# A change to a kernel

A Trainium2 kernel in raw Bass. Each change is traced through the code before it is run; then its result is given, and at the end why.

## The inputs

From the reference program:

~~~python
D_MODEL = 1024
BATCH = 1
SEQ = 256
DEPTH = 2
N_A = DEPTH // 2
N_B = DEPTH - N_A
CONV_WIDTH = 31
N_HEADS = 8
HEAD_DIM = 64
V_DIM = 2 * HEAD_DIM
QK_WIDTH = 2 * N_HEADS * HEAD_DIM
V_WIDTH = N_HEADS * V_DIM
N_BUCKETS = 32
MAX_DISTANCE = 128
Q_BLOCK = 128
N_EXPERTS = 16
N_GROUPS = 4
EXPERTS_PER_GROUP = N_EXPERTS // N_GROUPS
TOP_K = 2
D_EXPERT = 512
ALPHA = (2.0 * DEPTH) ** 0.25
BETA = (8.0 * DEPTH) ** -0.25
LN_EPS = 1e-5
DEPTH_2 = 1
ATTN_HEADS = 8
ATTN_KV_GROUPS = 2
IDX_HEADS = 4
IDX_DIM = 64
TOPK_MAX = 256
NUM_BUCKETS = 32
HGRN_HEADS = 4
HGRN_DIM = 128
HGRN_CHUNK = 64
CONV_W = 512
CONV_K = 3
D_FF = 4 * D_MODEL
ATTN_W = ATTN_HEADS * HEAD_DIM
KV_W = ATTN_KV_GROUPS * HEAD_DIM
HGRN_W = HGRN_HEADS * HGRN_DIM
N_BRANCH = 3
EPS = 1e-6
SPLITS = (ATTN_W, KV_W, KV_W,
          IDX_HEADS * IDX_DIM, IDX_DIM, IDX_HEADS,
          HGRN_W, HGRN_W, HGRN_W, HGRN_W,
          CONV_W, CONV_W, CONV_W,
          N_BRANCH * D_MODEL)
def setup_inputs(seed=0):
    out = dict(first_inputs(seed))
    for name, value in second_inputs(seed + 1).items():
        if name != "x":
            out[name + "_2"] = value
    return out
def setup_inputs(seed=0):
    import zlib
    import numpy as np
    out = dict(_drawn_inputs(seed))
    spreads = {}
    factors = {'b_subln_g': 2.743,
     'q_norm_g_2': 8.0,
     'k_norm_g_2': 8.0,
     'hgrn_norm_g_2': 8.0,
     'ln_mlp_g_2': 3.355}
    for name, (base, spread) in spreads.items():
        noise = np.random.default_rng([zlib.crc32(name.encode()), seed]).standard_normal(out[name].shape)
        drawn = base * np.exp(spread * noise) if base else spread * noise
        out[name] = __import__('jax').numpy.asarray(drawn.astype(out[name].dtype))
    for name, factor in factors.items():
        out[name] = (out[name] * factor).astype(out[name].dtype)
    return out
~~~

## The kernel

This version passes the check below. Parts that the changes do not touch are left out, as marked.

~~~python
from contextlib import ExitStack
import math
import concourse.bass as bass
from concourse import mybir
F32 = mybir.dt.float32
F32R = mybir.dt.float32r
I32 = mybir.dt.int32
ALU = mybir.AluOpType
ACT = mybir.ActivationFunctionType
AX = mybir.AxisListType.X
P = 128
D = 1024
T = 256
NT = T // P
KD = D // P
HALF = 512
RING = 3
BLK = 4096
LAYERS = 2
CONV = 31
DVE_CHUNKS = ((0, 1, 2, 3),)
PE_CHUNKS = (4, 5, 6, 7)
HEADS = 8
HD = 64
VD = 128
EXPERTS = 16
GROUPS = 4
PER_GROUP = EXPERTS // GROUPS
SLOTS = P
STEPS = GROUPS + 1
STEP_BLOCKS = 3 * PER_GROUP
ALPHA = (2.0 * LAYERS) ** 0.25
LN_EPS = 1e-5
RMS_EPS = 1e-6
LAMBDA_INIT = 0.8 - 0.6 * math.exp(-0.3 * 1)
MASKED = -1e30
TAKEN = -3e38
TOPK = min(256, T // 4)
IDX_HEADS = 4
HH = 4
CHUNK = 64
CW = 512
LEVELS = (2, 4, 8, 16, 32, 64, 128)
BIAS_LINE = 512
BETWEEN = {0: ("hg",), 1: ("gates", 0), 2: ("gates", 1), 3: ("gates", 2), 4: ("gates", 3), 5: ("gates", 4),
           6: ("gates", 5)}
C_AQ, C_AK, C_IQ, C_IK, C_HQ, C_HF, C_HI, C_HG, C_CB, C_CC, C_CH, C_GATES = (
    0, 512, 768, 1024, 1092, 1604, 2116, 2628, 3140, 3652, 4164, 4676)
IKW = C_HQ - C_IK
R_CLG, R_CLB, R_BDW, R_MIXG, R_MIXB, R_FFNG, R_FFNB, R_MIX2, R_MLP2, R_CW2 = (
    0, 8, 16, 24, 40, 56, 72, 88, 96, 104)
R_ROWS = 116
def program(nc, a, out):
    ctx = ExitStack()
    with ctx:
        def sb(name, shape, dt=F32):
            return ctx.enter_context(nc.sbuf_tensor(name, shape, dt))
        sems = {}
        def sem(name):
            if name not in sems:
                sems[name] = ctx.enter_context(nc.semaphore(name))
            return sems[name]
        ring = sb("ring", [P, RING, BLK])
        xtok = sb("xtok", [P, NT, D])
        res = sb("res", [P, NT, D])
        with nc.sbuf_tensor("rows0", [P, 2, D], F32) as rows0:
            pass
        mhT = sb("mhT", [P, 2, 4, T])
        mhT_hi, mhT_lo = (mhT[:, n, :, :] for n in range(2))
        rows = [rows0, sb("rows1", [P, 2, D])]
        ident = sb("ident", [P, P])
        ones = sb("ones", [P, P])
        mean_w = sb("mean_w", [P, P])
        earlier = sb("earlier", [P, P])
        iota = sb("iota", [P, SLOTS])
        lower_e = sb("lower_e", [P, PER_GROUP, PER_GROUP])
        first_g = sb("first_g", [P, GROUPS])
        index_g = sb("index_g", [P, GROUPS])
        pcol = sb("pcol", [P, R_ROWS])
        rw = sb("rw", [P, KD, EXPERTS])
        rbias = sb("rbias", [P, EXPERTS])
        eps_ln = sb("eps_ln", [P, 1])
        eps_rms = sb("eps_rms", [P, 1])
        lam = sb("lam", [P, 8])
        subg = sb("subg", [P, VD])
        qg = sb("qg", [P, HD])
        kg = sb("kg", [P, HD])
        hng = sb("hng", [P, VD])
        tables = sb("tables", [33, 2 * HEADS])
        stats = sb("stats", [P, NT, 2, 6])
        mv = sb("mv", [P, NT, 2])
        rstd = sb("rstd", [P, NT, 2])
        small = sb("small", [P, 448])
        ARENA = 17640
        arena = sb("arena", [P, ARENA])
        w_hi = [sb(f"w_hi{i}", [P, BLK // 2]) for i in range(2)]
        w_lo = [sb(f"w_lo{i}", [P, BLK // 2]) for i in range(2)]
        x_hi = sb("x_hi", [P, KD, T])
        x_lo = sb("x_lo", [P, KD, T])
        def carve(start):
            at = [start]
            def take(*shape):
                n = math.prod(shape)
                view = arena[:, at[0]:at[0] + n]
                at[0] += n
                assert at[0] <= ARENA, at[0]
                names = "abc"[:len(shape)]
                if len(shape) > 1:
                    view = view.rearrange(f"p ({' '.join(names)}) -> p {' '.join(names)}",
                                          **dict(zip(names, shape)))
                return view
# ... lines 112 to 140 left out
        NG = NT * GROUPS
# ... lines 142 to 167 left out
        A_AQ = take.at[0]
# ... lines 169 to 174 left out
        A_KA = take.at[0]
# ... lines 176 to 186 left out
        qe = zf
        def again(first, *shape):
            return carve(first)(*shape)
        relus = again(A_AQ, IDX_HEADS, T)
# ... lines 191 to 209 left out
        def tiny(*shape):
            n = math.prod(shape)
            v = small[:, at[0]:at[0] + n]
            at[0] += n
            assert at[0] <= small.shape[1], at[0]
            if len(shape) > 1:
                names = "abcd"[:len(shape)]
                v = v.rearrange(f"p ({' '.join(names)}) -> p {' '.join(names)}", **dict(zip(names, shape)))
            return v
# ... lines 219 to 252 left out
        lines = nc.dram_tensor("bias_lines", (2 * HEADS, BIAS_LINE), F32, kind="Internal")
        biases = nc.dram_tensor("biases", (P, 2, HEADS * T), F32, kind="Internal")
        banks = [ctx.enter_context(nc.psum_tensor(f"bank{i}", [P, HALF], F32)) for i in range(8)]
# ... lines 256 to 258 left out
        def use(label, b):
            uses[label] = (b, count[b], 0)
            count[b] += 1
        def use_loop(labels, times):
            per = [0] * 8
            for label, b in labels:
                per[b] += 1
            seen = [0] * 8
            for label, b in labels:
                uses[label] = (b, count[b] + seen[b], per[b])
                seen[b] += 1
            for b in range(8):
                count[b] += per[b] * times
        def nth(label, i):
            b, n, per = uses[label]
            return n + per * i if per else n
        def bank(label):
            return banks[uses[label][0]]
        def claim(pe, label, i=0):
            if uses[label][1] or uses[label][2]:
                pe.wait_ge(bank_free[uses[label][0]], nth(label, i))
        def ready(eng, label, i=0):
            eng.wait_ge(bank_ready[uses[label][0]], nth(label, i) + 1)
        def freed(eng, label, i=0):
            eng.wait_ge(bank_free[uses[label][0]], nth(label, i) + 1)
        def full(ins, label):
            ins.then_inc(bank_ready[uses[label][0]], 1)
        def free(ins, label):
            ins.then_inc(bank_free[uses[label][0]], 1)
        def use_transposes(name):
            for b in range(4):
                use((name, b), 4 + b)
# ... lines 291 to 309 left out
        def use_lin(label):
            use(label, lin[0] % 4)
            lin[0] += 1
# ... lines 313 to 343 left out
        units = [(qt, h) for qt in range(NT) for h in range(HEADS)]
# ... lines 345 to 412 left out
        slot_n, held = [0] * RING, [None] * RING
        def add(label, src, cols, read, per=0, slot=None):
            slot = len(order) % RING if slot is None else slot
            blocks[label] = dict(slot=slot, turn=slot_n[slot], before=held[slot], src=src, cols=cols, read=read, per=per)
            slot_n[slot] += 1
            held[slot] = (label, 0)
            order.append(label)
        def add_rounds(labels, times):
            for label in labels:
                slot_n[blocks[label]["slot"]] += times - 1
                held[blocks[label]["slot"]] = (label, times - 1)
        def wide(w, c0, n):
            return w[:, c0:c0 + n].rearrange("(k p) n -> p k n", p=P)
        def deep(w):
            return w.rearrange("(k p) n -> p k n", p=P)
# ... lines 428 to 433 left out
        MOE_ORDER = [("gate", 0), ("up", 0)]
# ... lines 435 to 438 left out
        def add_moe(l):
            per = STEP_BLOCKS // RING
            for kind, e in MOE_ORDER:
                if kind == "down":
                    read = ("y", l, 1) if e == PER_GROUP - 1 else ("down_read", l, e)
                else:
                    read = (kind, l, e)
                add((kind, l, e), None, D if kind == "down" else HALF, read, per)
            add_rounds([(kind, l, e) for kind, e in MOE_ORDER], STEPS)
# ... lines 448 to 474 left out
        MLP_ORDER = [("mu", 0), ("mu", 1), ("md", 0), ("md", 1)]
# ... lines 476 to 483 left out
        def add_splits(labels, times=1):
            for j, label in enumerate(labels):
                splits[label] = (n_splits[0] + j, len(labels) if times > 1 else 0)
                split_before[label] = ((labels[j - 1], 0), None) if j else (last_split[0], labels[-1])
            last_split[0] = (labels[-1], times - 1)
            n_splits[0] += len(labels) * times
        def nth_split(label, i=0):
            n, per = splits[label]
            return n + per * i if per else n
        def moe_splits(l):
            return [(kind, l, e) for e in range(PER_GROUP) for kind in ("gate", "up")]
# ... lines 495 to 503 left out
        def half_rows(label):
            return min(KD, BLK // blocks[label]["cols"]) // 2
        def ring_half(label, hb):
            b = blocks[label]
            n = half_rows(label) * b["cols"]
            return ring[:, b["slot"], hb * n:(hb + 1) * n]
        def part(which, label, hb):
            return which[hb][:, 0:half_rows(label) * blocks[label]["cols"]]
        def multiplied(eng, label, i):
            r = blocks[label]["read"]
            if r == "md_read":
                eng.wait_ge(sem("md_read"), 2 * i + label[1] + 1)
            else:
                ready(eng, r, i)
        def low(eng, ops, label, hb, i=0):
            eng.wait_ge(hi_made[hb], nth_split(label, i) + 1)
            first, later = split_before[label]
            if hb == 0 and first is not None:
                eng.wait_ge(lo0_read, nth_split(label, i))
            elif first is not None:
                if isinstance(i, int) and i == 0:
                    multiplied(eng, *first)
                elif later is not None:
                    multiplied(eng, later, i - 1)
                else:
                    multiplied(eng, first[0], i)
            ops.tensor_tensor(part(w_lo, label, hb).bitcast(F32R), ring_half(label, hb), part(w_hi, label, hb),
                              ALU.subtract).then_inc(lo_made[hb], 1)
        def skipped_splits(eng, sems_, l):
            for s_ in sems_:
                eng.wait_ge(s_, nth_split(("gate", l, 0), GROUPS))
                eng.sem_inc(s_, 2 * PER_GROUP)
        def block(label):
            b = blocks[label]
            w = ring[:, b["slot"], 0:BLK if b["cols"] != IKW else KD * IKW]
            return w.rearrange("p (k n) -> p k n", n=b["cols"])
        def landed(pe, label, i=0):
            b = blocks[label]
            pe.wait_ge(slot_landed[b["slot"]], 16 * (b["turn"] + 1) + 16 * b["per"] * i)
        def was_read(eng, label, i=0):
            r = blocks[label]["read"]
            if label in splits:
                eng.wait_ge(lo_made[1], nth_split(label, i) + 1)
            elif r[0] == "down_read":
                eng.wait_ge(sem(f"down_read{r[1]}"), (PER_GROUP - 1) * i + r[2] + 1)
            else:
                ready(eng, r, i)
        def spilled(eng, l):
            eng.wait_ge(sem(f"over_known{l}"), 1)
            return eng.value_load(over_group[l][0:1, 0:1], min_val=0, max_val=1)
        def skipped(eng, sems_, labels):
            for label in labels:
                last = (ready if sems_ is bank_ready else freed)
                last(eng, label, GROUPS - 1)
                eng.sem_inc(sems_[uses[label][0]], uses[label][2])
        blk = ctx.enter_context(nc.Block())
        def unit_heads(u):
            return 4 * (u // 2) + u % 2, 4 * (u // 2) + u % 2 + 2
        @blk.sync
        def _(sp):
            sp.dma_start(xtok[:], a["x"][0].rearrange("(t p) d -> p t d", p=P)).then_inc(sem("x_in"), 16)
            def load(label, src=None):
                b = blocks[label]
                sp.dma_start(block(label), b["src"] if src is None else src)\
                  .then_inc(slot_landed[b["slot"]], 16)
            def slot_free(label):
                if blocks[label]["before"] is not None:
                    was_read(sp, *blocks[label]["before"])
            def stream(first, last):
                for label in order[first:last]:
                    slot_free(label)
                    load(label)
            def load_expert(l, j, group):
                kind, e = MOE_ORDER[j]
                w = a[f"moe_w_{kind}"][l].rearrange("e (k p) n -> p e k n", p=P)
                load((kind, l, e), w[:, bass.ds(group * PER_GROUP + e, 1), :, :].rearrange("p e k n -> p (e k) n"))
# ... lines 580 to 584 left out
                def rest(i, group, following):
                    for j in range(RING, STEP_BLOCKS):
                        kind, e = MOE_ORDER[j - RING]
                        was_read(sp, (kind, l, e), i)
                        load_expert(l, j, group)
                    if following is None:
                        return
                    for j in range(RING):
                        kind, e = MOE_ORDER[j + STEP_BLOCKS - RING]
                        was_read(sp, (kind, l, e), i)
                        load_expert(l, j, following)
# ... lines 596 to 619 left out
            def load_mlp(m, i):
                kind, j = MLP_ORDER[m]
                if kind == "mu":
                    src = wmu[:, :, bass.ds(i * 2 + j, 1), :].rearrange("p k j n -> p k (j n)")
                else:
                    src = wmd[:, bass.ds(i * 2 + j, 1), :, :].rearrange("p j k n -> p (j k) n")
                load((kind, j), src)
# ... lines 627 to 638 left out
        def _(pool):
# ... lines 640 to 649 left out
            def par(dst, src, name):
                pool.dma_start(dst, src).then_inc(sem(name), 16)
# ... lines 652 to 690 left out
            def tok(n):
                r = rows[n % 2]
                pool.wait_ge(sem(f"rows{n}"), 32)
                pool.wait_ge(sem(f"ln{n}_xhat"), NT)
                gr = r[:, 0:1, :].broadcast_to([P, NT, D])
                br = r[:, 1:2, :].broadcast_to([P, NT, D])
                g.tensor_tensor(xtok[:], res[:], gr, ALU.mult).then_inc(sem(f"ln{n}_tok"), 1)
                pool.wait_ge(sem(f"ln{n}_tok"), 1)
                g.tensor_tensor(xtok[:], xtok[:], br, ALU.add).then_inc(sem(f"ln{n}_tok"), 1)
                if n + 2 < 2 * LAYERS:
                    pool.wait_ge(sem(f"ln{n}_tok"), 2)
                    load_rows(n + 2)
            def load_rows(n):
                l = n // 2
                gsrc, bsrc = (a["ln_mix_g"], a["ln_mix_b"]) if n % 2 == 0 else (a["ln_ffn_g"], a["ln_ffn_b"])
                for k, src in enumerate((gsrc, bsrc)):
                    pool.dma_start(rows[n % 2][:, k, :], src[l:l + 1, :].broadcast_to([P, D]))\
                        .then_inc(sem(f"rows{n}"), 16)
            def experts(l):
                def copy(i):
                    g.tensor_copy(xg, xg_all[:, :, bass.ds(i * SLOTS, SLOTS)]).then_inc(sem(f"xg{l}"), 1)
# ... lines 712 to 716 left out
                def next_copy(i):
                    pool.wait_ge(sem(f"xg_lo{l}"), i)
                    copy(i)
# ... lines 720 to 771 left out
        def _(act):
            s = nc.scalar
            def par(dst, src, name):
                act.dma_start(dst, src).then_inc(sem(name), 16)
            def chunks(v):
                return v.rearrange("l (c p) -> (l c) p", p=P)
            par(b1row[0:1, :], a["a_b_pw1"], "par_b1")
            def copy(dst, src):
                return s.activation(dst, src, ACT.Copy)
            def scaled(dst, src, c, gain, shift):
                if gain is None:
                    return copy(dst, src)
                if shift is None:
                    return s.activation(dst, src, ACT.Copy, scale=pcol[:, gain + c:gain + c + 1])
                return s.activation(dst, src, ACT.Identity, scale=pcol[:, gain + c:gain + c + 1],
                                    bias=pcol[:, shift + c:shift + c + 1])
            def router_T(name, gain, shift):
                for b in (0, 2):
                    ready(act, (name, b))
                    for c in (2 * b, 2 * b + 1):
                        last = scaled(router_x[:, c, :], bank((name, b))[:, c % 2 * T:c % 2 * T + T], c, gain, shift)
                    free(last, (name, b))
            def high_T(name, gain=None, shift=None):
                for b in range(4):
                    ready(act, (name, b))
                    for c in (2 * b, 2 * b + 1):
                        last = scaled(x_hi[:, c, :].bitcast(F32R), bank((name, b))[:, c % 2 * T:c % 2 * T + T], c, gain,
                                      shift)
                    last.then_inc(sem("x_hi"), 1)
            def high(label, hb, i=0):
                if hb == 0:
                    landed(act, label, i)
                if splits[label] != (0, 0):
                    act.wait_ge(hi_read[hb], nth_split(label, i))
                copy(part(w_hi, label, hb).bitcast(F32R), ring_half(label, hb)).then_inc(hi_made[hb], 1)
            def highs(label, i=0):
                for hb in range(2):
                    high(label, hb, i)
            def std(n, eps):
                for t in range(NT):
                    act.wait_ge(sem(f"{n}_var"), t + 1)
                    s.activation(rstd[:, t, 0:1], mv[:, t, 1:2], ACT.Sqrt, bias=eps[:]).then_inc(sem(f"{n}_std"), 1)
            high_T("x")
            highs(("pw1", "a", 0))
# ... lines 816 to 825 left out
            for half in range(2):
# ... lines 827 to 849 left out
                for b in range(1 + half):
# ... lines 851 to 853 left out
                    free(last, ("glu", half, b))
            def diagonals(j, first=False):
                for n, c in enumerate(PE_CHUNKS):
                    if not first:
                        act.wait_ge(sem(f"diag{n}_read"), j)
                    s.activation(diag[:, n, :], ident[:], ACT.Copy, scale=wdw[:, bass.ds(j * KD + c, 1)])\
                     .then_inc(sem(f"diag{n}"), 1)
# ... lines 861 to 870 left out
            def biases_by_query(table):
                for q in range(4):
                    ready(act, ("bias", table, q))
                    free(copy(shifted[:, table, q * HALF:(q + 1) * HALF], bank(("bias", table, q))[:]),
                         ("bias", table, q))
# ... lines 876 to 882 left out
            for c in range(KD):
                s.activation(conv[:, c, :], conv[:, c, :], ACT.Silu, scale=pcol[:, R_CLG + c:R_CLG + c + 1],
                             bias=pcol[:, R_CLB + c:R_CLB + c + 1]).then_inc(sem("conv_silu"), 1)
            for h in range(2):
                act.wait_ge(sem("conv_silu"), KD // 2 * (h + 1))
                c = slice(KD // 2 * h, KD // 2 * (h + 1))
                copy(x_hi[:, c, :].bitcast(F32R), conv[:, c, :]).then_inc(sem("conv_hi"), 1)
            biases_by_query(1)
            highs(("pw2", 1))
            def experts(l):
# ... lines 893 to 904 left out
                def step(i, following):
                    def hidden_T(e):
                        ready(act, ("hT", l, e), i)
                        free(copy(hxT[:, e % 2, :, :], bank(("hT", l, e))[:].rearrange("p (j n) -> p j n", j=4)),
                             ("hT", l, e))
# ... lines 910 to 956 left out
            def weights(u):
                qt, h = units[u]
                n = (qt + 1) * P
                act.wait_ge(sem("dmax"), u + 1)
                for m in range(2):
                    s.activation(prob[:, u % 2, m, 0:n], logit[:, u % 2, m, 0:n], ACT.Exp,
                                 bias=dneg[:, u % 2, m:m + 1], accum_out=dsum[:, u % 2, m:m + 1])\
                     .then_inc(sem("dexp"), 1)
            def weights_T(u):
                qt, h = units[u]
                ready(act, ("pT", u))
                free(copy(diffT[:, u % 2, 0:qt + 1, :],
                          bank(("pT", u))[:, 0:(qt + 1) * P].rearrange("p (k n) -> p k n", n=P)), ("pT", u))
# ... lines 970 to 985 left out
            def mean_square(n, arrived, of):
                for t in range(NT):
                    act.wait_ge(sem(arrived), of[t])
                    s.activation(res[:, t, :], xtok[:, t, :], ACT.Square, accum_out=mv[:, t, 0:1])\
                     .then_inc(sem(f"{n}_sq"), 1)
                for t in range(NT):
                    act.wait_ge(sem(f"{n}_sq"), t + 1)
                    s.activation(rstd[:, t, 0:1], mv[:, t, 0:1], ACT.Sqrt, scale=1.0 / D, bias=eps_rms[:])\
                     .then_inc(sem(f"{n}_std"), 1)
# ... lines 995 to 1004 left out
            act.wait_ge(sem("qk_ms"), 1)
            s.activation(qkstd, qkms, ACT.Sqrt, scale=1.0 / HD, bias=eps_rms[:]).then_inc(sem("qk_std"), 1)
            for n in range(4):
                ready(act, ("hf", n))
# ... lines 1009 to 1029 left out
            act.wait_ge(sem("hz"), 2)
            s.activation(ez, ez, ACT.Ln, bias=one1[:]).then_inc(sem("hz"), 1)
            s.activation(kk, zf, ACT.Sigmoid, scale=-1.0).then_inc(sem("hk"), 1)
            for qt in range(NT):
                n = (qt + 1) * P
                for b in range(2):
# ... lines 1036 to 1038 left out
                    for j in range(2):
                        last = s.activation(relus[:, 2 * j + b, 0:n], bank(("is", qt, b))[:, j * T:j * T + n], ACT.Relu)
                    free(last, ("is", qt, b))
            for name, dst, coming in (("cc", cc, "ch"), ("cb", cb, "hg")):
                high(coming, 0)
# ... lines 1044 to 1049 left out
            def weights2(qt, u):
                n = (qt + 1) * P
                k = qt * 4 + u
                act.wait_ge(sem("amax"), k + 1)
                for j in range(2):
                    s.activation(s2[:, u % 2, j, 0:n], s2[:, u % 2, j, 0:n], ACT.Exp,
                                 bias=aneg[:, u % 2, j:j + 1],
                                 accum_out=asum[:, qt, unit_heads(u)[j]:unit_heads(u)[j] + 1]).then_inc(sem("aexp"), 1)
            def weights2_T(qt, u):
                ready(act, ("p2T", qt, u, 0))
                free(copy(pT2[:, 0, 0:qt + 1, :],
                          bank(("p2T", qt, u, 0))[:, 0:(qt + 1) * P].rearrange("p (k n) -> p k n", n=P)),
                     ("p2T", qt, u, 0))
# ... lines 1063 to 1088 left out
            free(copy(att01, bank("lev01")[:].rearrange("p (h t) -> p h t", h=HH)), "lev01")
            for t in range(NT):
                act.wait_ge(sem("hms"), t + 1)
                s.activation(hstd[:, t, :], hms[:, t, :], ACT.Sqrt, scale=1.0 / VD, bias=eps_rms[:])\
                 .then_inc(sem("hstd"), 1)
            ready(act, ("yhT", 0))
            free(copy(yhT[:, 0:2, :], bank(("yhT", 0))[:].rearrange("p (c t) -> p c t", c=2)), ("yhT", 0))
            highs(("out", 0))
            high_T("mixed")
            highs(("out", 1))
            highs(("mu", 0), 0)
            mean_square("rm1", "mixed_in", (1, 2))
            high_T("rm1", R_MLP2)
            def mlp(i, following):
                def relu(j):
                    for t in range(NT):
                        ready(act, ("mu", j, t), i)
                        free(s.activation(mr[:, j, t, :], bank(("mu", j, t))[:], ACT.Relu), ("mu", j, t))
                def hidden_high(j):
                    for t in range(NT):
                        ready(act, ("mT", j, t), i)
                        copy(mhT_hi[:, :, t * P:(t + 1) * P].bitcast(F32R),
                             bank(("mT", j, t))[:].rearrange("p (c n) -> p c n", c=4)).then_inc(sem("mh_hi"), 1)
                highs(("mu", 1), i)
                relu(0)
                high(("md", 0), 0, i)
                hidden_high(0)
                high(("md", 0), 1, i)
                relu(1)
                high(("md", 1), 0, i)
                hidden_high(1)
                high(("md", 1), 1, i)
                if following:
                    highs(("mu", 0), i + 1)
            with act.Fori(0, 3) as i:
                mlp(i, True)
            mlp(3, False)
        CONSTS = 9
        NORMS = {"ln0": 0, "ln1": 1, "ln2": 2, "ln3": 3}
        @blk.tensor
        def _(pe):
            mm, tr = nc.tensor.matmul, nc.tensor.transpose
            def transposes(name, src):
                for b in range(4):
                    claim(pe, (name, b))
                    for c in (2 * b, 2 * b + 1):
                        for t in range(NT):
                            at = c % 2 * T + t * P
                            last = tr(bank((name, b))[:, at:at + P], src[:, t, c * P:(c + 1) * P], ident[:])
                    full(last, (name, b))
            def have_T(name):
                for b in range(4):
                    freed(pe, (name, b))
            def split_product(label, units, w_moves, xh=x_hi, xl=x_lo, i=0, bias=None, start=True, stop=True):
                rows_ = half_rows(label)
                for hb in range(2):
                    pe.wait_ge(lo_made[hb], nth_split(label, i) + 1)
                    wide_ = dict(n=blocks[label]["cols"])
                    wh, wl = (part(w, label, hb).rearrange("p (k n) -> p k n", **wide_).bitcast(F32R) for w in (w_hi, w_lo))
                    for u, (use_, cols, xs, ws) in enumerate(units):
                        if hb == 0 and start:
                            claim(pe, use_, i)
                        for n, (x_, w_) in enumerate(((xh, wh), (xl, wh), (xh, wl))):
                            for k in range(rows_):
                                xk = x_[:, hb * rows_ + k, xs].bitcast(F32R)
                                wk = w_[:, k, ws]
                                still, moving = (xk, wk) if w_moves else (wk, xk)
                                last = mm(bank(use_)[:, 0:cols], still, moving, start=start and (hb, n, k) == (0, 0, 0),
                                          stop=stop and (hb, n, k) == (1, 2, rows_ - 1) and bias is None)
                            if n == 1 and u == len(units) - 1:
                                last.then_inc(hi_read[hb], 1)
                        if hb == 0 and u == len(units) - 1:
                            last.then_inc(lo0_read, 1)
                        if hb:
                            if bias is not None:
                                last = mm(bank(use_)[:, 0:cols], ones[0:1, :], bias, start=False, stop=True)
                            if blocks[label]["read"] != "md_read":
                                full(last, use_)
                            elif u == len(units) - 1:
                                last.then_inc(sem("md_read"), 1)
            def linear_tok(name, label, cols=HALF, bias=None, i=0):
                whole = name if isinstance(name, tuple) else (name,)
                split_product(label, [((*whole, t), cols, slice(t * P, (t + 1) * P), slice(0, cols)) for t in range(NT)],
                              True, i=i, bias=bias)
            def linear_T(name, label, n0=0):
                split_product(label, [((name, n0 + n), T, slice(0, T), slice(n * P, (n + 1) * P)) for n in range(4)],
                              False)
            pe.wait_ge(sem("ident"), 1)
            pe.wait_ge(sem("x_in"), 16)
            transposes("x", xtok)
            def glu_T(half):
                pe.wait_ge(sem("glu"), (half + 1) * NT)
                for b in range(2):
                    claim(pe, ("glu", half, b))
                    for j in range(2):
                        c = 4 * half + 2 * b + j
                        for t in range(NT):
                            last = tr(bank(("glu", half, b))[:, j * T + t * P:j * T + (t + 1) * P],
                                      glu[:, t, c * P:(c + 1) * P], ident[:])
                    full(last, ("glu", half, b))
            def pw1(kind, half):
                c0 = (D if kind == "g" else 0) + half * HALF
                linear_tok(("pw1", kind, half), ("pw1", kind, half), bias=b1row[0:1, c0:c0 + HALF])
            have_T("x")
            pe.wait_ge(sem("c0"), 2)
# ... lines 1194 to 1213 left out
            def taps(j, start=False, stop=False):
                for n, c in enumerate(PE_CHUNKS):
                    pe.wait_ge(sem(f"diag{n}"), j + 1)
                    ins = mm(bank(("tap", c))[:, 0:T], diag[:, n, :], hpad[:, c, bass.ds(j, T)], start=start, stop=stop)
                    if stop:
                        full(ins, ("tap", c))
                    else:
                        ins.then_inc(sem(f"diag{n}_read"), 1)
# ... lines 1222 to 1225 left out
            taps(0, start=True)
            with pe.Fori(1, CONV - 1) as j:
                taps(j)
            taps(CONV - 1, stop=True)
# ... lines 1230 to 1233 left out
            def over_channels(name, src):
                claim(pe, name)
                for k in range(KD):
                    last = mm(bank(name)[:, 0:T], mean_w[:], src[:, k, :], start=k == 0, stop=k == KD - 1)
                full(last, name)
            def bias_lines(table):
                for q in range(4):
                    claim(pe, ("bias", table, q))
                    full(mm(bank(("bias", table, q))[:], reverse, shifted[:, table, q * HALF:(q + 1) * HALF],
                            start=True, stop=True), ("bias", table, q))
# ... lines 1244 to 1253 left out
            def norm_T(name):
                pe.wait_ge(sem(f"{name}_xhat"), NT)
                transposes(name, res)
                have_T(name)
            def experts(l):
# ... lines 1259 to 1304 left out
                def step(i):
                    def into(kind, e):
                        split_product((kind, l, e), [((kind, l, e), HALF, slice(0, P), slice(0, HALF))], True,
                                      xh=xg_hi, xl=xg_lo, i=i)
                    def hidden_T(e):
                        claim(pe, ("hT", l, e), i)
                        freed(pe, ("up", l, e), i)
                        for j in range(4):
                            last = tr(bank(("hT", l, e))[:, j * P:(j + 1) * P], hx[:, e % 2, j * P:(j + 1) * P], ident[:])
                        full(last, ("hT", l, e))
# ... lines 1315 to 1375 left out
            def scores(u):
                qt, h = units[u]
                claim(pe, ("s", u))
                n, d0 = (qt + 1) * P, h % 2 * HD
                for m in range(2):
                    c = m * 4 + h // 2
                    last = mm(bank(("s", u))[:, m * T:m * T + n], qT[d0:d0 + HD, c, qt * P:(qt + 1) * P],
                              kT[d0:d0 + HD, c, 0:n], start=True, stop=True)
                full(last, ("s", u))
# ... lines 1385 to 1418 left out
            def pieces(label, srcs):
                claim(pe, label)
                for j, src in enumerate(srcs):
                    for t in range(NT):
                        last = tr(bank(label)[:, j * T + t * P:j * T + (t + 1) * P], src(t), ident[:])
                full(last, label)
# ... lines 1425 to 1444 left out
            def scores2(k):
                qt, u = k // 4, k % 4
                n = (qt + 1) * P
                claim(pe, ("s2", qt, u))
                for j in range(2):
                    d0, c = u % 2 * HD, u // 2 * 2 + j
                    last = mm(bank(("s2", qt, u))[:, j * T:j * T + n], qaT[d0:d0 + HD, c, qt * P:(qt + 1) * P],
                              kaT[d0:d0 + HD, u // 2, 0:n], start=True, stop=True)
                full(last, ("s2", qt, u))
# ... lines 1454 to 1479 left out
            for b in range(2):
                pieces(("yaT", b), [lambda t, c=2 * b + j: yat[:, t, c * P:(c + 1) * P] for j in range(2)])
            for n in range(len(LEVELS) + 1):
                q_, k_ = (qh, kk) if n == 0 else (qe, ke)
# ... lines 1484 to 1490 left out
                if n in BETWEEN:
                    linear_tok(BETWEEN[n], BETWEEN[n] if len(BETWEEN[n]) > 1 else BETWEEN[n][0])
            claim(pe, "lev01")
            pe.wait_ge(sem("hqk"), len(LEVELS) + 2)
# ... lines 1495 to 1508 left out
            for b in range(2):
                pieces(("yhT", b), [lambda t, c=2 * b + j: yh[:, t, c * P:(c + 1) * P] for j in range(2)])
            for b in range(2):
                freed(pe, ("yaT", b))
                freed(pe, ("yhT", b))
            pe.wait_ge(sem("yc"), 1)
            for br, src in enumerate((yaT, yhT, ycT)):
                landed(pe, ("branch", br))
                for t in range(NT):
                    for h in range(2):
                        claim(pe, ("branch", br, t, h))
                        for k in range(4):
                            last = mm(bank(("branch", br, t, h))[:], src[:, k, t * P:(t + 1) * P],
                                      block(("branch", br))[:, k, h * HALF:(h + 1) * HALF], start=k == 0, stop=k == 3)
                        full(last, ("branch", br, t, h))
            pe.wait_ge(sem("mixed"), 1)
            transposes("mixed", mixed)
            have_T("mixed")
            for h in range(2):
                linear_tok(("out", h), ("out", h))
            norm_T("rm1")
            def mlp(i, first=False, last_=False):
                for j in range(2):
                    linear_tok(("mu", j), ("mu", j), i=i)
                for j in range(2):
                    for t in range(NT):
                        claim(pe, ("mT", j, t), i)
                        pe.wait_ge(sem("mh"), 4 * i + 2 * j + t + 1)
                        for c in range(4):
                            last = tr(bank(("mT", j, t))[:, c * P:(c + 1) * P], mh[:, j, t, c * P:(c + 1) * P], ident[:])
                        full(last, ("mT", j, t))
                    for t in range(NT):
                        freed(pe, ("mT", j, t), i)
                    split_product(("md", j), [(("md", t, h), HALF, slice(t * P, (t + 1) * P), slice(h * HALF, (h + 1) * HALF))
                                              for t in range(NT) for h in range(2)], True, mhT_hi, mhT_lo, i,
                                  start=first and j == 0, stop=last_ and j == 1)
            mlp(0, first=True)
            with pe.Fori(1, 3) as i:
                mlp(i)
            mlp(3, last_=True)
        @blk.vector
        def _(dve):
            v = nc.vector
            chain = [0]
            def link(ins):
                chain[0] += 1
                ins.then_inc(sem("dve_chain"), 1)
                dve.wait_ge(sem("dve_chain"), chain[0])
            def lows(label, i=0):
                for hb in range(2):
                    low(dve, v, label, hb, i)
            def router_T(name, gain, shift):
                for b in (1, 3):
                    ready(dve, (name, b))
                    for c in (2 * b, 2 * b + 1):
                        last = v.tensor_scalar(router_x[:, c, :], bank((name, b))[:, c % 2 * T:c % 2 * T + T],
                                               pcol[:, gain + c:gain + c + 1], pcol[:, shift + c:shift + c + 1],
                                               ALU.mult, ALU.add)
                    free(last, (name, b))
            low_Ts = [0]
            def low_T(name, gain=None, shift=None):
                for b in range(4):
                    low_Ts[0] += 1
                    dve.wait_ge(sem("x_hi"), low_Ts[0])
                    if shift is not None:
                        for c in (2 * b, 2 * b + 1):
                            last = v.tensor_scalar(ln1_x[:, c, :], bank((name, b))[:, c % 2 * T:c % 2 * T + T],
# ... lines 1576 to 1578 left out
                    cs = slice(2 * b, 2 * b + 2)
                    if shift is not None:
                        last = v.tensor_tensor(x_lo[:, cs, :].bitcast(F32R), ln1_x[:, cs, :], x_hi[:, cs, :], ALU.subtract)
                    elif gain is None:
                        last = v.tensor_tensor(x_lo[:, cs, :].bitcast(F32R),
                                               bank((name, b))[:].rearrange("p (c t) -> p c t", c=2), x_hi[:, cs, :],
                                               ALU.subtract)
                    else:
                        for c in (2 * b, 2 * b + 1):
                            last = v.scalar_tensor_tensor(x_lo[:, c, :].bitcast(F32R),
                                                          bank((name, b))[:, c % 2 * T:c % 2 * T + T],
                                                          pcol[:, gain + c:gain + c + 1], x_hi[:, c, :],
                                                          ALU.mult, ALU.subtract)
                    free(last, (name, b))
            def bcast(x, *shape):
                return x.broadcast_to([P, *shape])
# ... lines 1595 to 1628 left out
            for h in range(2):
                dve.wait_ge(sem("conv_hi"), h + 1)
                for c in (4 * h, 4 * h + 2):
                    v.tensor_tensor(x_lo[:, c:c + 2, :].bitcast(F32R), conv[:, c:c + 2, :], x_hi[:, c:c + 2, :],
                                    ALU.subtract).then_inc(sem("conv_lo"), 1)
            dve.wait_ge(sem("par_b2"), 16)
            link(v.scalar_tensor_tensor(res[:], xtok[:], ALPHA, bcast(b2row.unsqueeze(1), NT, D), ALU.mult, ALU.add))
# ... lines 1636 to 1641 left out
            def layer_norm(n):
                for t in range(NT):
                    for h in range(2):
                        ins = v.bn_stats(stats[:, t, h, :], res[:, t, h * HALF:(h + 1) * HALF])
                    link(ins)
                    v.bn_aggr(mv[:, t, :], stats[:, t, :, :]).then_inc(sem(f"{n}_var"), 1)
                for t in range(NT):
                    dve.wait_ge(sem(f"{n}_std"), t + 1)
                    link(v.reciprocal(rstd[:, t, 1:2], rstd[:, t, 0:1]))
                    v.tensor_scalar(res[:, t, :], res[:, t, :], mv[:, t, 0:1], rstd[:, t, 1:2], ALU.subtract, ALU.mult)\
                        .then_inc(sem(f"{n}_xhat"), 1)
            def rms_norm(n):
                for t in range(NT):
                    dve.wait_ge(sem(f"{n}_std"), t + 1)
                    link(v.reciprocal(rstd[:, t, 1:2], rstd[:, t, 0:1]))
                    v.tensor_scalar(res[:, t, :], xtok[:, t, :], rstd[:, t, 1:2], None, ALU.mult)\
                        .then_inc(sem(f"{n}_xhat"), 1)
            def experts(l):
# ... lines 1660 to 1733 left out
                def split_x(i):
                    dve.wait_ge(sem(f"xg{l}"), i + 1)
                    v.tensor_copy(xg_hi.bitcast(F32R), xg).then_inc(sem(f"xg_hi{l}"), 1)
                    dve.wait_ge(sem(f"xg_hi{l}"), i + 1)
                    v.tensor_tensor(xg_lo.bitcast(F32R), xg, xg_hi, ALU.subtract).then_inc(sem(f"xg_lo{l}"), 1)
                def step(i, following):
                    for e in range(PER_GROUP):
# ... lines 1741 to 1808 left out
            def logits(u):
                qt, h = units[u]
                n = (qt + 1) * P
                ready(dve, ("s", u))
                b = bank(("s", u))[:].rearrange("p (m k) -> p m k", m=2)[:, :, 0:n]
                free(v.scalar_tensor_tensor(logit[:, u % 2, :, 0:n], b, HD ** -0.5,
                                            bcast(bias1[:, h:h + 1, P - qt * P:T], 2, n), ALU.mult, ALU.add), ("s", u))
                freed(dve, ("s", u))
                v.tensor_reduce(dneg[:, u % 2, :], logit[:, u % 2, :, 0:n], AX, ALU.max, negate=True)\
                    .then_inc(sem("dmax"), 1)
            def difference(u):
                qt, h = units[u]
                n = (qt + 1) * P
                dve.wait_ge(sem("dexp"), 2 * (u + 1))
                link(v.reciprocal(dinv[:, u % 2, :], dsum[:, u % 2, :]))
                link(v.tensor_scalar(prob[:, u % 2, 1, 0:n], prob[:, u % 2, 1, 0:n], dinv[:, u % 2, 1:2], lam[:, 5:6],
                                     ALU.mult, ALU.mult))
                if u >= 2:
                    ready(dve, ("pT", u - 2))
                v.scalar_tensor_tensor(diffp[:, u % 2, 0:n], prob[:, u % 2, 0, 0:n], dinv[:, u % 2, 0:1],
                                       prob[:, u % 2, 1, 0:n], ALU.mult, ALU.subtract).then_inc(sem("diffp"), 1)
            def heads_out(qt, b):
                ready(dve, ("o", qt, b))
                free(v.tensor_copy(otok[:, qt, b * HALF:(b + 1) * HALF], bank(("o", qt, b))[:]), ("o", qt, b))
# ... lines 1833 to 1869 left out
            for t in range(NT):
                dve.wait_ge(sem("ln3_xhat"), t + 1)
                link(v.tensor_tensor(xtok[:, t, :], res[:, t, :], rows[1][:, 0, :], ALU.mult))
                v.tensor_tensor(xtok[:, t, :], xtok[:, t, :], rows[1][:, 1, :], ALU.add).then_inc(sem("ln3_tok"), 1)
            rms_norm("rm0")
            low_T("rm0", R_MIX2)
# ... lines 1876 to 1926 left out
            G = gcum.rearrange("p h t -> p (h t)")
# ... lines 1928 to 1981 left out
            def heads2_out(qt):
                dve.wait_ge(sem("aexp"), 8 * (qt + 1))
                link(v.reciprocal(ainv[:, qt, :], asum[:, qt, :]))
                ready(dve, ("o2", qt))
                free(v.tensor_tensor(yat[:, qt, :].rearrange("p (h d) -> p h d", h=HEADS),
                                     bank(("o2", qt))[:].rearrange("p (h d) -> p h d", h=HEADS),
                                     bcast(ainv[:, qt, :].unsqueeze(2), HEADS, HD), ALU.mult), ("o2", qt))
# ... lines 1989 to 2082 left out
            for h in range(2):
                if h:
                    low(dve, v, ("mu", 0), 0, 0)
                for t in range(NT):
                    x = xtok[:, t, h * HALF:(h + 1) * HALF]
                    ready(dve, ("out", h, t))
                    free(v.tensor_tensor(x, x, bank(("out", h, t))[:], ALU.add), ("out", h, t))
                    if h:
                        freed(dve, ("out", h, t))
                        v.tensor_copy(mark, eps_ln[:]).then_inc(sem("mixed_in"), 1)
            low(dve, v, ("mu", 0), 1, 0)
            rms_norm("rm1")
            low_T("rm1", R_MLP2)
            def mlp(i, following):
                def squared(j):
                    for t in range(NT):
                        freed(dve, ("mu", j, t), i)
                        v.tensor_tensor(mh[:, j, t, :], mr[:, j, t, :], mr[:, j, t, :], ALU.mult).then_inc(sem("mh"), 1)
                def hidden_low(j):
                    for t in range(NT):
                        dve.wait_ge(sem("mh_hi"), 4 * i + 2 * j + t + 1)
                        cols = slice(t * P, (t + 1) * P)
                        free(v.tensor_tensor(mhT_lo[:, :, cols].bitcast(F32R),
                                             bank(("mT", j, t))[:].rearrange("p (c n) -> p c n", c=4),
                                             mhT_hi[:, :, cols], ALU.subtract), ("mT", j, t))
                lows(("mu", 1), i)
                squared(0)
                low(dve, v, ("md", 0), 0, i)
                hidden_low(0)
                low(dve, v, ("md", 0), 1, i)
                squared(1)
                low(dve, v, ("md", 1), 0, i)
                hidden_low(1)
                low(dve, v, ("md", 1), 1, i)
                if following:
                    lows(("mu", 0), i + 1)
            with dve.Fori(0, 3) as i:
                mlp(i, True)
            mlp(3, False)
            dve.wait_ge(sem("md_read"), 8)
            for t in range(NT):
                for h in range(2):
                    cols = slice(h * HALF, (h + 1) * HALF)
                    ins = v.tensor_tensor(res[:, t, cols], xtok[:, t, cols], bank(("md", t, h))[:], ALU.add)
                ins.then_inc(sem("result"), 1)
_INS = ["x", "a_w_pw1", "a_b_pw1", "a_w_dw", "a_b_dw", "a_ln_g", "a_ln_b", "a_w_pw2", "a_b_pw2", "w_kv", "b_w_q",
# ... lines 2129 to 2132 left out
def bucket_onehot():
    import numpy as np
    n_buckets, exact, far = 32, 16, 128
    dist = (T - 1) - np.arange(BIAS_LINE)
    near = np.maximum(dist, 1).astype(np.float32)
    large = exact + (np.log(near / np.float32(exact)) / np.float32(math.log(far / exact))
                     * np.float32(n_buckets - exact)).astype(np.int32)
    bucket = np.where(dist < exact, dist, np.minimum(large, n_buckets - 1))
    rows = np.arange(n_buckets + 1)[:, None]
    return np.where(dist >= 0, rows == bucket, rows == n_buckets).astype(np.float32)
def kernel(**inputs):
    import numpy as _np
    import concourse.bacc as _bacc
    from concourse import mybir as _mybir
    from concourse.bass_utils import run_bass_kernel_spmd as _run
    nc = _bacc.Bacc("TRN2", target_bir_lowering=False, num_devices=1)
    arrays, args = {}, {}
    for name in _INS + ["bucket_onehot"]:
        x = bucket_onehot() if name == "bucket_onehot" else _np.ascontiguousarray(inputs[name])
        arrays[f"in_{name}_dram"] = x
        args[name] = nc.dram_tensor(f"in_{name}_dram", x.shape, _mybir.dt.from_np(x.dtype), kind="ExternalInput").ap()
    out = nc.dram_tensor("out_0_dram", (1, T, D), F32, kind="ExternalOutput").ap()
# ... lines 2155 to 2158 left out
~~~

## The check

Each version is built for the chip and then run in the instruction-level simulator with its race detector on. The run must end, and the outputs must be finite and agree with the reference within bounds. A version can fail by a data race, a semaphore race, a deadlock, NaN or inf, wrong values, a read of memory that it has not written, or a refusal by the build. The simulator fills memory that was never written with NaN and refuses most reads of bytes that still belong to an earlier tile.

## Change 1, to the kernel above

~~~diff
--- before.py
+++ after.py
@@ -63,11 +63,13 @@
         ring = sb("ring", [P, RING, BLK])
         xtok = sb("xtok", [P, NT, D])
         res = sb("res", [P, NT, D])
-        with nc.sbuf_tensor("rows0", [P, 2, D], F32) as rows0:
-            pass
-        mhT = sb("mhT", [P, 2, 4, T])
-        mhT_hi, mhT_lo = (mhT[:, n, :, :] for n in range(2))
-        rows = [rows0, sb("rows1", [P, 2, D])]
+        rows, mhT_hi, mhT_lo = [], [], []
+        for i in range(2):
+            with nc.sbuf_tensor(f"rows{i}", [P, 2, D], F32) as gains:
+                rows.append(gains)
+            mhT = sb(f"mhT{i}", [P, 2, 4, T])
+            mhT_hi.append(mhT[:, 0, :, :])
+            mhT_lo.append(mhT[:, 1, :, :])
         ident = sb("ident", [P, P])
         ones = sb("ones", [P, P])
         mean_w = sb("mean_w", [P, P])
@@ -1107,7 +1109,7 @@
                 def hidden_high(j):
                     for t in range(NT):
                         ready(act, ("mT", j, t), i)
-                        copy(mhT_hi[:, :, t * P:(t + 1) * P].bitcast(F32R),
+                        copy(mhT_hi[j][:, :, t * P:(t + 1) * P].bitcast(F32R),
                              bank(("mT", j, t))[:].rearrange("p (c n) -> p c n", c=4)).then_inc(sem("mh_hi"), 1)
                 highs(("mu", 1), i)
                 relu(0)
@@ -1139,9 +1141,12 @@
             def have_T(name):
                 for b in range(4):
                     freed(pe, (name, b))
-            def split_product(label, units, w_moves, xh=x_hi, xl=x_lo, i=0, bias=None, start=True, stop=True):
+            def split_product(label, units, w_moves, xh=x_hi, xl=x_lo, i=0, bias=None, start=True, stop=True,
+                              between=None):
                 rows_ = half_rows(label)
                 for hb in range(2):
+                    if hb and between is not None:
+                        between()
                     pe.wait_ge(lo_made[hb], nth_split(label, i) + 1)
                     wide_ = dict(n=blocks[label]["cols"])
                     wh, wl = (part(w, label, hb).rearrange("p (k n) -> p k n", **wide_).bitcast(F32R) for w in (w_hi, w_lo))
@@ -1166,10 +1171,10 @@
                                 full(last, use_)
                             elif u == len(units) - 1:
                                 last.then_inc(sem("md_read"), 1)
-            def linear_tok(name, label, cols=HALF, bias=None, i=0):
+            def linear_tok(name, label, cols=HALF, bias=None, i=0, between=None):
                 whole = name if isinstance(name, tuple) else (name,)
                 split_product(label, [((*whole, t), cols, slice(t * P, (t + 1) * P), slice(0, cols)) for t in range(NT)],
-                              True, i=i, bias=bias)
+                              True, i=i, bias=bias, between=between)
             def linear_T(name, label, n0=0):
                 split_product(label, [((name, n0 + n), T, slice(0, T), slice(n * P, (n + 1) * P)) for n in range(4)],
                               False)
@@ -1528,20 +1533,22 @@
                 linear_tok(("out", h), ("out", h))
             norm_T("rm1")
             def mlp(i, first=False, last_=False):
-                for j in range(2):
-                    linear_tok(("mu", j), ("mu", j), i=i)
-                for j in range(2):
+                def hidden_T(j):
                     for t in range(NT):
                         claim(pe, ("mT", j, t), i)
                         pe.wait_ge(sem("mh"), 4 * i + 2 * j + t + 1)
                         for c in range(4):
                             last = tr(bank(("mT", j, t))[:, c * P:(c + 1) * P], mh[:, j, t, c * P:(c + 1) * P], ident[:])
                         full(last, ("mT", j, t))
+                linear_tok(("mu", 0), ("mu", 0), i=i)
+                linear_tok(("mu", 1), ("mu", 1), i=i, between=lambda: hidden_T(0))
+                for j in range(2):
                     for t in range(NT):
                         freed(pe, ("mT", j, t), i)
                     split_product(("md", j), [(("md", t, h), HALF, slice(t * P, (t + 1) * P), slice(h * HALF, (h + 1) * HALF))
-                                              for t in range(NT) for h in range(2)], True, mhT_hi, mhT_lo, i,
-                                  start=first and j == 0, stop=last_ and j == 1)
+                                              for t in range(NT) for h in range(2)], True, mhT_hi[j], mhT_lo[j], i,
+                                  start=first and j == 0, stop=last_ and j == 1,
+                                  between=None if j else lambda: hidden_T(1))
             mlp(0, first=True)
             with pe.Fori(1, 3) as i:
                 mlp(i)
@@ -2102,9 +2109,9 @@
                     for t in range(NT):
                         dve.wait_ge(sem("mh_hi"), 4 * i + 2 * j + t + 1)
                         cols = slice(t * P, (t + 1) * P)
-                        free(v.tensor_tensor(mhT_lo[:, :, cols].bitcast(F32R),
+                        free(v.tensor_tensor(mhT_lo[j][:, :, cols].bitcast(F32R),
                                              bank(("mT", j, t))[:].rearrange("p (c n) -> p c n", c=4),
-                                             mhT_hi[:, :, cols], ALU.subtract), ("mT", j, t))
+                                             mhT_hi[j][:, :, cols], ALU.subtract), ("mT", j, t))
                 lows(("mu", 1), i)
                 squared(0)
                 low(dve, v, ("md", 0), 0, i)
~~~

### Trace

1. The hunks in order.
 - Allocation: `rows0`, `mhT` and `rows1` become a loop. Each `rows{i}` is closed and `mhT{i}` is opened after it; `mhT_hi` and `mhT_lo` become lists.
 - ACT `hidden_high(j)`: writes `mhT_hi[j]`.
 - PE `split_product` and `linear_tok`: new `between`, called before the hb=1 wait.
 - PE `mlp`: `hidden_T(0)` moves between the halves of ("mu", 1), `hidden_T(1)` between the halves of ("md", 0). Touches the mT, mu and md banks, `mh`, `lo_made`, `hi_read`, `lo0_read`.
 - DVE `hidden_low(j)`: writes `mhT_lo[j]` and reads `mhT_hi[j]`.

2. Space and aliasing. `rows{i}` is 2*1024*4 = 8192 bytes per partition; `mhT{i}` is 2*4*256*4 = 8192 bytes. Before, the live total was `mhT` plus `rows1`, 16384 bytes. After, it is `mhT0` plus `mhT1`, again 16384. Each `mhT{i}` is opened at the point where `rows{i}` was released and has equal size, so nothing else falls on the rows. Names stay unique.

3. Is `rows[1]` still in use when `mhT1` is first written? The last printed reads that name `rows[1]` are DVE's ln3 pair, `rows[1][:, 0, :]` and `rows[1][:, 1, :]`, the second ending in `ln3_tok`. `load_rows(n + 2)` stops at n = 3, so no later DMA fills it. The first write to `mhT1` is ACT `hidden_high(1)` at i=0, after `ready(act, ("mT", 1, t), i)`. That comes from PE transposes waiting on `mh`, incremented by DVE's `squared(1)`, long after ln3; between them lie semaphore-linked stages (`rms_norm("rm0")`, attention, "out", `rms_norm("rm1")`). The mh wait carries DVE's earlier completions. Ordered. As layer-norm rows, `rows[0]` serves n = 0 and 2, and `mhT0` is first written at the same late place as the old `mhT`.

4. Is every operand legal? `mhT_hi[j]` is [P, 4, T]; the column slice is [P, 4, 128], matching `"p (c n) -> p c n", c=4`. In md, `half_rows` is min(8, 4096/1024)//2 = 2, so `hb * rows_ + k` reaches 3. Writers still bitcast to F32R, as does the reader. DVE reads one PSUM input and one SBUF input. The lambda in `None if j else lambda: hidden_T(1)` is called within the same `split_product`, so it has no late binding trouble.

5. Trip i=0 by hand, first half. PE runs mu0 and raises `hi_read[0]`, `lo0_read`, `hi_read[1]` and the two ("mu", 0, t) banks. ACT `highs(("mu", 1), 0)` needs only mu0's `hi_read`; DVE `lows(("mu", 1), 0)` needs mu0's `lo0_read` for hb 0 and mu0 multiplied for hb 1. So both halves of mu1's split are made without mu1 having run. PE runs mu1 hb 0, then `hidden_T(0)` waits for `mh` >= 1, then 2. DVE's `squared(0)` follows `lows` and waits `freed(("mu", 0, t))`, given by ACT `relu(0)`, which follows `highs(("mu", 1))`. Neither needs mu1's second half. The possible cycle is broken there.

6. Meanwhile ACT passes to `high(("md", 0), 0)`, needing `hi_read[0]` from mu1 hb 0: already issued ahead of the transposes. `low(("md", 0), 0)` on DVE needs `lo0_read` from the same half. ACT `hidden_high(0)` and DVE `hidden_low(0)` then need mT0, which PE has issued. PE's mu1 hb 1 waits `lo_made[1]`, made before `squared(0)`. It raises `hi_read[1]`, releasing `high(("md", 0), 1)`, and fills ("mu", 1, t), releasing `low(("md", 0), 1)`, `relu(1)` and `squared(1)`.

7. Second half. PE waits `freed(("mT", 0, t))`, from `hidden_low(0)`, then runs md0 hb 0 with `lo_made[0]`. `hidden_T(1)` waits `mh` >= 3, then 4: `squared(1)` needs `low(("md", 0), 1)` and `relu(1)`, both fed by mu1 hb 1. Does ACT's `high(("md", 1), 0)`, which precedes `hidden_high(1)`, block? It needs `hi_read[0]` from md0 hb 0, placed before the transposes. DVE `low(("md", 1), 0)` needs `lo0_read` of md0, also hb 0. Then md0 hb 1 waits only the ready `lo_made[1]`. `high(("md", 1), 1)` needs md0 hb 1, and DVE's last `low` needs `md_read` >= 2i+1, incremented there. md1 waits mT1 freed, which comes before that `low`. The trip closes.

8. Trip i=1 has `mh` waits 5, 6 and 7, 8; trip 3 has 13 to 16. DVE increments in exactly that order, and PE still waits in it. At i=3 `following` is False and md1 stops; `md_read` ends at 8, matching the final wait.

9. WAR on the hidden tiles. ACT writes `mhT_hi[1]` after mT1's transposes, which now precede md0 hb 1; md0 reads `mhT_hi[0]`, a different tile. Md1 of the earlier trip, the last reader of index 1, is ahead of those transposes on PE, and the Trainium skill's TensorE page states that MATMULs complete in program order. For index 0, md0 of trip i precedes mT0 of trip i+1. DVE writes `mhT_lo[j]` only after `mh_hi`, so it inherits this. `mh` tiles are rewritten a trip later, after DVE's `hidden_low` has waited through ACT on the transposes that read them.

10. PSUM. Transposes now fall inside the open mu1 group. The skill's PSUM page says a first matmul clears bits over its whole bank on the quadrants it writes, so mT0 must not share a bank with ("mu", 1, t). If it did, `claim(pe, ("mT", 0, t))` would also wait for mu1's release and stall. The calls assigning the MLP labels are left out. Four ("md", t, h) sums stay open across all trips, leaving four banks for four mu and four mT labels. If assigned in label order over those four, mT0 falls on mu0's banks and mT1 on mu1's, and both claims are met: mu0 freed by `relu(0)`, mu1 by `relu(1)`. Mapping both mT pairs onto mu0's banks also works. Putting mT0 on mu1's banks would deadlock; no printed line shows that.

11. Ring loads: `was_read` for a split label waits `lo_made[1]`, and steps 5 to 7 show these increments appear in the old DVE order. The exact MLP slot choices are left out, but no wait on PE's moved transposes enters ahead of a load through printed lines.

12. Weighing. No certain fault was found. The riskiest access is ACT's write of `mhT_hi[1]` during md0's second half, closed by the per-j tiles. The remaining risk is the unseen bank map, with deadlock as the consequence if mT0 shares with mu1. A pass is forecast.

Verdict before the run: it passes the check (chance of passing: 83 in 100).

### Result

The version passed the check.

## Why change 1 passed

A near version failed with a data race:

~~~text
RaceCondition: Single-core race (core 0)
WRITE(mhT) without proper synchronization with prior op READ(mhT) which is PE instruction #4839, but this WRITE is only synchronized with PE instructions through #4824.
Prior Instruction I-6964 :  PE Matmult out=[dt.float32@bank5_set:[[512, 128], [1, 512]]] in=[dt.float32r@w_lo1_set+512:[[2048, 128], [1, 512]], dt.float32r@mhT_set+512:[[2048, 128], [1, 128]]] start_tensor_calc=False stop_tensor_calc=False tile_size=(128, 128) tile_position=(0, 0) 
[cut]
~~~

From that version to this one:

~~~diff
--- before.py
+++ after.py
@@ -64,9 +64,11 @@
         xtok = sb("xtok", [P, NT, D])
         res = sb("res", [P, NT, D])
-        with nc.sbuf_tensor("rows0", [P, 2, D], F32) as rows0:
-            pass
-        mhT = sb("mhT", [P, 2, 4, T])
-        mhT_hi, mhT_lo = (mhT[:, n, :, :] for n in range(2))
-        rows = [rows0, sb("rows1", [P, 2, D])]
+        rows, mhT_hi, mhT_lo = [], [], []
+        for i in range(2):
+            with nc.sbuf_tensor(f"rows{i}", [P, 2, D], F32) as gains:
+                rows.append(gains)
+            mhT = sb(f"mhT{i}", [P, 2, 4, T])
+            mhT_hi.append(mhT[:, 0, :, :])
+            mhT_lo.append(mhT[:, 1, :, :])
         ident = sb("ident", [P, P])
         ones = sb("ones", [P, P])
@@ -1108,5 +1110,5 @@
                     for t in range(NT):
                         ready(act, ("mT", j, t), i)
-                        copy(mhT_hi[:, :, t * P:(t + 1) * P].bitcast(F32R),
+                        copy(mhT_hi[j][:, :, t * P:(t + 1) * P].bitcast(F32R),
                              bank(("mT", j, t))[:].rearrange("p (c n) -> p c n", c=4)).then_inc(sem("mh_hi"), 1)
                 highs(("mu", 1), i)
@@ -1545,5 +1547,5 @@
                         freed(pe, ("mT", j, t), i)
                     split_product(("md", j), [(("md", t, h), HALF, slice(t * P, (t + 1) * P), slice(h * HALF, (h + 1) * HALF))
-                                              for t in range(NT) for h in range(2)], True, mhT_hi, mhT_lo, i,
+                                              for t in range(NT) for h in range(2)], True, mhT_hi[j], mhT_lo[j], i,
                                   start=first and j == 0, stop=last_ and j == 1,
                                   between=None if j else lambda: hidden_T(1))
@@ -2108,7 +2110,7 @@
                         dve.wait_ge(sem("mh_hi"), 4 * i + 2 * j + t + 1)
                         cols = slice(t * P, (t + 1) * P)
-                        free(v.tensor_tensor(mhT_lo[:, :, cols].bitcast(F32R),
+                        free(v.tensor_tensor(mhT_lo[j][:, :, cols].bitcast(F32R),
                                              bank(("mT", j, t))[:].rearrange("p (c n) -> p c n", c=4),
-                                             mhT_hi[:, :, cols], ALU.subtract), ("mT", j, t))
+                                             mhT_hi[j][:, :, cols], ALU.subtract), ("mT", j, t))
                 lows(("mu", 1), i)
                 squared(0)
~~~

The easiest place to break is the hidden tile's reuse inside one trip. With `between=None if j else lambda: hidden_T(1)`, the transposes for j = 1 are issued between the two halves of ("md", 0). ACT's `hidden_high(1)` waits only `ready(act, ("mT", 1, t), i)`, so its wait covers PE work through those transposes and not md0's second half, which still reads the hidden operand.

The line that keeps this right is `copy(mhT_hi[j][:, :, t * P:(t + 1) * P].bitcast(F32R),` together with `mhT_hi[j], mhT_lo[j]` in the md product: the write for j = 1 goes to `mhT1` while md0 reads `mhT0`.

The near version had one `mhT`. Its message reports a WRITE(mhT) synchronized with PE only through #4824 against a READ by #4839, a Matmult with `w_lo1_set` and `mhT_set`, thus a second-half md product. The cut text does not name the writer; it is likely `hidden_high(1)`.

In the kernel before the change, the j = 1 transposes stood after the whole of md0, so the same wait covered its reads. Reuse across trips holds because md1 of one trip is issued before the next trip's j = 1 transposes. The rule comes from the code and the message.

On a chip. No chip run of this version is shown, and a pass in the simulator leaves that open.

The trace in hindsight. The forecast was right. Step 9 decided it: md0's second half reads index 0 while `hidden_high(1)` writes index 1, and the earlier trip's md1 precedes the transposes on PE. Steps 5 to 7 traced the wait cycle correctly. Step 5 says that `highs(("mu", 1), 0)` needs only mu0's `hi_read`; it also waits in `landed(act, label, i)` for the ring load, which step 11 takes up, so the forecast is unharmed. Step 10 rested on the left-out bank assignment, and step 11 on left-out slot choices; the result settles both for this build in the simulator, with no deadlock or bank conflict. Step 3's order between the ln3 reads of `rows[1]` and the first `mhT1` write ran partly through left-out stages; the clean race check settles it there.

To carry over. When a producer is moved ahead of the second half of a product, check whether the consumer's wait on that producer was also what protected the product's operand from being overwritten; if so, the operand needs a second buffer, or the consumer a wait that also covers the product's second half.
